# A change to a kernel

A Trainium2 kernel in Tile for eight cores. Each change is traced through the code before it is run; then its result is given, and at the end why.

## The inputs

From the reference program:

~~~python
D_MODEL = 1024
BATCH = 1
SEQ = 512
DEPTH = 1
CHUNK = 64
N_META = 16
PAD_FRONT = CHUNK - N_META
SSD_EXPAND = 2
SSD_INNER = SSD_EXPAND * D_MODEL
SSD_HEAD_DIM = 64
SSD_HEADS = SSD_INNER // SSD_HEAD_DIM
SSD_GROUPS = 8
SSD_HPG = SSD_HEADS // SSD_GROUPS
SSD_STATE = 128
SSD_CONV = 4
SSD_GN = SSD_GROUPS * SSD_STATE
SSD_XBC = SSD_INNER + 2 * SSD_GN
POOL_WIDTH = D_MODEL
POOL_WINDOWS = (2, 4, 8, 16)
POOL_GROUPS = len(POOL_WINDOWS)
POOL_GROUP_DIM = POOL_WIDTH // POOL_GROUPS
N_BRANCH = 2
COL_Z = 0
COL_XBC = COL_Z + SSD_INNER
COL_DT = COL_XBC + SSD_XBC
COL_POOL = COL_DT + SSD_HEADS
COL_GATE = COL_POOL + POOL_WIDTH
IN_COLS = COL_GATE + N_BRANCH * D_MODEL
N_EXPERTS = 16
N_EXPERT_GROUPS = 4
EXPERTS_PER_GROUP = N_EXPERTS // N_EXPERT_GROUPS
TOP_K = 2
D_EXPERT = 512
DN_ALPHA = (2.0 * DEPTH) ** 0.25
DN_BETA = (8.0 * DEPTH) ** -0.25
LN_EPS = 1e-5
RMS_EPS = 1e-5
kernel_name = "hybrid_ssd_pool_moe_deepnorm"
~~~

The reference program's inputs, by name, type and shape, before any split over the cores:

~~~text
x: bfloat16 [1, 512, 1024]
meta_tokens: bfloat16 [16, 1024]
ln_in_g: bfloat16 [1024]
ln_in_b: bfloat16 [1024]
w_router: bfloat16 [1024, 16]
w_in: bfloat16 [1, 1024, 9248]
conv_w: bfloat16 [1, 4, 4096]
conv_b: bfloat16 [1, 4096]
dt_bias: bfloat16 [1, 32]
a_log: bfloat16 [1, 32]
d_skip: bfloat16 [1, 32]
ssd_norm_w: bfloat16 [1, 2048]
w_ssd_out: bfloat16 [1, 2048, 1024]
w_pool: bfloat16 [1, 4, 256, 256]
pool_scale: bfloat16 [1, 1024]
b_gate: bfloat16 [1, 2048]
w_out: bfloat16 [1, 1024, 1024]
ln1_g: bfloat16 [1, 1024]
ln1_b: bfloat16 [1, 1024]
w_exp_gate: bfloat16 [1, 16, 1024, 512]
w_exp_up: bfloat16 [1, 16, 1024, 512]
w_exp_down: bfloat16 [1, 16, 512, 1024]
ln2_g: bfloat16 [1, 1024]
ln2_b: bfloat16 [1, 1024]
~~~

## The kernel

This version passes the check below. Parts that the changes do not touch are left out, as marked.

~~~python
import numpy as np
import ml_dtypes
from concourse import mybir
import concourse.bass as bass
F32 = mybir.dt.float32
BF = mybir.dt.bfloat16
U32 = mybir.dt.uint32
I32 = mybir.dt.int32
ALU = mybir.AluOpType
ACT = mybir.ActivationFunctionType
AX = mybir.AxisListType
G8 = [list(range(8))]
COL_Z, COL_X, COL_B, COL_C = 0, 2048, 4096, 5120
COL_DT, COL_POOL, COL_GATE = 6144, 6176, 7200
ALPHA = 2.0 ** 0.25
EPS = 1e-5
CAP = 96
WINDOWS = (2, 4, 8, 16)
def input_shard_spec():
    a8 = ("core_a", "core_b", "hbm")
    return {
        "dt_bias": (None, a8),
# ... lines 23 to 31 left out
    }
def bc(ap, axis, n):
    shape = list(ap.shape)
    shape[axis] = n
    return ap.broadcast_to(shape)
def _consts():
    k = np.arange(128)
    ident = np.eye(128)
# ... lines 40 to 47 left out
    avg = 0.5 * pair
    dif = ident - 0.5 * pair
# ... lines 50 to 63 left out
def kernel(tc, ins, outs):
    nc = tc.nc
    V, S, T, P, SP = nc.vector, nc.scalar, nc.tensor, nc.gpsimd, nc.sync
# ... lines 67 to 72 left out
    def nosync(a, b):
        tc.add_manual_dep(a.ins, b.ins.name, mybir.DependencyInfo(mybir.DependencyClass.NoSync, mybir.DependencyReason.DATA), reason="order")
    def coll(dst, src, stream=None, **kw):
        with tc.collective(replica_groups=G8, shared_outs=[dst], sems=1, stream=stream) as cc:
            inc = cc.remote_dma_broadcast_einops(dst, src, remote_sem=cc.sems[0], **kw)
            cc.wait_inc(cc.sems[0], inc, acquire=[dst])
# ... lines 79 to 81 left out
    ):
        cst = kp.tile([128, 1536], BF, name="cst")
        ident, triu, tris, iota, avg, dif = (cst[:, i * 128:(i + 1) * 128] for i in range(6))
        sel = cst[:, 768:1536].rearrange("p (i t) -> p i t", i=4)
        eps = kp.tile([128, 1], F32, name="eps")
        V.memset(eps[:], EPS)
        ones = kp.tile([128, 128], BF, name="ones")
        V.memset(ones[:], 1.0)
        wssd = wp.tile([128, 16, 1024], BF, name="wssd")
        wout = wp.tile([128, 8, 1024], BF, name="wout")
        wg = [wp.tile([128, 8, 512], BF, name=f"wg{e}") for e in range(2)]
        wu = [wp.tile([128, 8, 512], BF, name=f"wu{e}") for e in range(2)]
        wd = [wp.tile([128, 4, 1024], BF, name=f"wd{e}") for e in range(2)]
        wr = wp.tile([128, 8, 16], BF, name="wr")
        own = kp.tile([128, 512], BF, name="own")
        YA = kp.tile([128, 8, 2, 64], BF, name="YA")
        GA = kp.tile([128, 8, 3, 64], BF, name="GA")
        g1p = kp.tile([128, 8, 64], F32, name="g1p")
        hown = kp.tile([128, 512], F32, name="hown")
        hhi = kp.tile([128, 512], BF, name="hhi")
        hlo = kp.tile([128, 512], BF, name="hlo")
        mTz = kp.tile([128, 8, 192], BF, name="mTz")
        mhalf = kp.tile([128, 1], F32, name="mhalf")
        V.memset(mhalf[:], -0.5)
        warmz = kp.tile([128, 512], BF, name="warmz")
        P.memset(warmz[:], 0.0)
        avgf = kp.tile([128, 128], F32, name="avgf")
        diff = kp.tile([128, 128], F32, name="diff")
        def rstd(dst, var, p):
            P.tensor_scalar(out=dst[:p], in0=var, scalar1=EPS, scalar2=None, op0=ALU.add)
            P.tensor_tensor(out=dst[:p], in0=dst[:p], in1=mhalf[:p], op=ALU.pow)
        lnexps = []
        def warm(pool, tag, n, after=None, rhs=None):
            wt = pool.tile([128, 512], F32, name=tag, bufs=1)
            for _ in range(n):
                m = T.matmul(wt[:], lhsT=warmz[:, 0:128], rhs=warmz[:] if rhs is None else rhs, start=True, stop=True)
                if after is not None:
                    nosync(m, after)
        def ln_stats(xx, p, pool, tag, after=None):
            st = pool.tile([128, 2, 6], F32, name=f"st{tag}")
            mv = pool.tile([128, 2], F32, name=f"mv{tag}")
            rs = pool.tile([128, 1], F32, name=f"rs{tag}")
            for j in range(2):
                b = V.bn_stats(out=st[:p, j, :], in_=xx[:p, j * 512:(j + 1) * 512])
                if after is not None:
                    nosync(b, after)
            V.bn_aggr(out=mv[:p, :], in_=st[:p].rearrange("p a b -> p (a b)"))
            lnexps.append(S.activation(out=rs[:p], in_=mv[:p, 1:2], func=ACT.Ln, bias=eps[:p, 0:1]))
            lnexps.append(S.activation(out=rs[:p], in_=rs[:p], func=ACT.Exp, scale=-0.5))
            return mv, rs
        def split(src, hi, lo, eng):
            eng.tensor_scalar(out=hi[:], in0=src, scalar1=ALPHA, scalar2=None, op0=ALU.mult)
            V.scalar_tensor_tensor(out=lo[:], in0=src, scalar=ALPHA, in1=hi[:], op0=ALU.mult, op1=ALU.subtract)
        def ln_half(xx, pool, ps, pname, tag, after=None, table=None):
            st = pool.tile([128, 6], F32, name=f"st{tag}")
            mv = pool.tile([128, 2], F32, name=f"mv{tag}")
            ms = pool.tile([128, 3], F32, name=f"ms{tag}")
            vv = pool.tile([128, 1], F32, name=f"vv{tag}")
            rs = pool.tile([128, 1], F32, name=f"rs{tag}")
            b = V.bn_stats(out=st[:], in_=xx)
            if after is not None:
                nosync(b, after)
            V.bn_aggr(out=mv[:], in_=st[:])
            pp = ps.tile([128, 3], F32, name=pname, bufs=1)
            T.matmul(pp[:, 0:2], lhsT=avgf[:], rhs=mv[:], start=True, stop=True)
            T.matmul(pp[:, 2:3], lhsT=diff[:], rhs=mv[:, 0:1], start=True, stop=True)
            V.tensor_copy(out=ms[:], in_=pp[:])
            V.scalar_tensor_tensor(out=vv[:], in0=ms[:, 2:3], scalar=ms[:, 2:3], in1=ms[:, 1:2], op0=ALU.mult, op1=ALU.add)
            if table is None:
                rstd(rs, vv[:], 128)
            else:
                for q in (S.activation(out=rs[:], in_=vv[:], func=ACT.Ln, bias=eps[:, 0:1]),
                          S.activation(out=rs[:], in_=rs[:], func=ACT.Exp, scale=-0.5)):
                    nosync(q, table)
            return ms, rs
        with tc.sbuf_pool(name="pa", bufs=1) as pa, tc.psum_pool(name="psA", bufs=1) as ps:
            xt = {i: pa.tile([128, 1024], BF, name=f"x{i}") for i in range(5)}
# ... lines 159 to 163 left out
            wDt = pa.tile([128, 8, 4], BF, name="wDt")
            prow = pa.tile([8, 512], BF, name="prow")
            lrow = pa.tile([16, 128], BF, name="lrow")
            hp = pa.tile([128, 3, 4], BF, name="hp")
            pmat = pa.tile([128, 3, 128], BF, name="pmat")
            wpl2 = pa.tile([128, 2, 128], BF, name="wpl2")
            prow2 = pa.tile([8, 512], BF, name="prow2")
# ... lines 171 to 176 left out
            for i in (1, 2, 3):
                SP.dma_start(out=xt[i][:], in_=x[i * 128 - 16:i * 128 + 112, :])
            S.dma_start(out=lrow[0:8, :], in_=ins["ln_in_g"].rearrange("(k p) -> k p", p=128))
            S.dma_start(out=lrow[8:16, :], in_=ins["ln_in_b"].rearrange("(k p) -> k p", p=128))
            S.dma_start(out=xt[4][0:16], in_=x[496:512, :])
            nle = S.preload_act_table_set("natural_log_exp_and_others")
# ... lines 183 to 191 left out
            SP.dma_start(out=wX[:, :, 384:512], in_=w_in[:, :, bass.ds(pid_sp * 128 + COL_C, 128)])
            SP.dma_start(out=hp[:, 0, :], in_=bc(ins["dt_bias"], 0, 128))
            SP.dma_start(out=hp[:, 1, :], in_=bc(ins["a_log"], 0, 128))
            SP.dma_start(out=wDt[:], in_=w_in[:, :, bass.ds(pid_sp * 4 + COL_DT, 4)], allow_slow_non_contiguous=True)
            SP.dma_start(out=prow[4:5, 0:256], in_=ins["conv_b"][:, bass.ds(pid_sp * 256, 256)])
            for q in range(2):
                SP.dma_start(out=prow[4:5, 256 + q * 128:384 + q * 128], in_=ins["conv_b"][:, bass.ds(pid_sp * 128 + 2048 + q * 1024, 128)])
            SP.dma_start(out=cst[:, 128:768], in_=c_dram[:, 128:768])
            for h in range(2):
                SP.dma_start(out=own[h * 64:(h + 1) * 64, :], in_=x[bass.ds(pid_sp * 64, 64), h * 512:(h + 1) * 512])
            SP.dma_start(out=wr[:], in_=ins["w_router"].rearrange("(k p) c -> p k c", p=128))
            l1row = kp.tile([16, 128], BF, name="l1row")
            SP.dma_start(out=l1row[0:8, :], in_=ins["ln1_g"][0].rearrange("(k p) -> k p", p=128))
            SP.dma_start(out=l1row[8:16, :], in_=ins["ln1_b"][0].rearrange("(k p) -> k p", p=128))
            SP.dma_start(out=wZ, in_=w_in[:, :, bass.ds(pid_sp * 256 + COL_Z, 256)])
            SP.dma_start(out=wGt, in_=w_in[:, :, bass.ds(pid_sp * 256 + COL_GATE, 256)])
            SP.dma_start(out=hp[:, 2, :], in_=bc(ins["d_skip"], 0, 128))
            SP.dma_start(out=prow2[0:1, 0:256], in_=ins["ssd_norm_w"][:, :])
            SP.dma_start(out=prow2[0:1, 256:512], in_=ins["b_gate"][:, :])
            SP.dma_start(out=prow2[1:2, 0:128], in_=ins["pool_scale"][:, :])
            SP.dma_start(out=cst[:, 768:1536], in_=c_dram[:, 768:1536])
            lnp = {}
            for n in ("ln_in_g", "ln_in_b"):
                lnp[n] = kp.tile([128, 512], BF, name=n)
                src = ins[n].rearrange("(h c) -> h c", h=2) if len(ins[n].shape) == 1 else ins[n].rearrange("o (h c) -> (o h) c", h=2)
                for h in range(2):
                    SP.dma_start(out=lnp[n][h * 64:(h + 1) * 64, :], in_=bc(src[h:h + 1, :], 0, 64))
            SP.dma_start(out=pmat[:], in_=p_dram[bass.ds(pid_sp, 1)].rearrange("o p (a t) -> (o p) a t", a=3))
            for q in range(4):
                SP.dma_start(out=wssd[:, q * 4:(q + 1) * 4, :], in_=ins["w_ssd_out"][0].rearrange("(k p) c -> p k c", p=128)[:, q * 4:(q + 1) * 4, :])
            for n in ("ln1_g", "ln1_b", "ln2_g", "ln2_b"):
                lnp[n] = kp.tile([128, 512], BF, name=n)
                src = ins[n].rearrange("(h c) -> h c", h=2) if len(ins[n].shape) == 1 else ins[n].rearrange("o (h c) -> (o h) c", h=2)
                for h in range(2):
                    SP.dma_start(out=lnp[n][h * 64:(h + 1) * 64, :], in_=bc(src[h:h + 1, :], 0, 64))
            for q in range(2):
                SP.dma_start(out=wout[:, q * 4:(q + 1) * 4, :], in_=ins["w_out"][0].rearrange("(k p) c -> p k c", p=128)[:, q * 4:(q + 1) * 4, :])
            def load_half(dst, src, q, n):
                SP.dma_start(out=dst[:, q * n:(q + 1) * n, :], in_=src.rearrange("(k p) c -> p k c", p=128)[:, q * n:(q + 1) * n, :])
# ... lines 231 to 236 left out
            cwf = pa.tile([128, 4, 8], F32, name="cwf")
            cwf2 = pa.tile([128, 4, 8], F32, name="cwf2")
            hbg = pa.tile([128, 2], F32, name="hbg")
            gb = pa.tile([128, 2, 8], F32, name="gb")
            dg = pa.tile([128, 2, 4, 128], BF, name="dg")
            hT = pa.tile([128, 8, 528], BF, name="hT")
            xraw = pa.tile([128, 4, 532], BF, name="xraw")
            V.memset(xraw[:, :, 0:3], 0.0)
            xbc = pa.tile([128, 4, 528], BF, name="xbc")
            gate = pa.tile([128, 3, 512], BF, name="gate")
            zs = pa.tile([128, 4, 256], BF, name="zs")
            pl = pa.tile([128, 5, 128], BF, name="pl")
            wC = pa.tile([128, 8, 128], BF, name="wC")
            warm(ps, "py", 7)
            def load_gb(after):
                pl_ = ps.tile([128, 16], BF, name="py", bufs=1)
                T.transpose(pl_[:], lrow[:], ident[:16, :16])
                nosync(V.tensor_copy(out=gb[:].rearrange("p a k -> p (a k)"), in_=pl_[:]), after)
            halves = ((0, 256), (256, 272))
            def evac_ln(k, o, n, src):
                if n == 256 and k >= 4:
                    S.activation(out=hT[:, k, o:o + n], in_=src, func=ACT.Identity, scale=gb[:, 0, k:k + 1], bias=gb[:, 1, k:k + 1])
                else:
                    V.tensor_scalar(out=hT[:, k, o:o + n], in0=src, scalar1=gb[:, 0, k:k + 1], scalar2=gb[:, 1, k:k + 1], op0=ALU.mult, op1=ALU.add)
            def pool_weights():
                for c in range(2):
                    pp = ps.tile([128, 8, 128], BF, name="mm", bufs=2)
                    for k in range(8):
                        T.transpose(pp[:, k, :], wPl[:, k, c * 128:(c + 1) * 128], ident)
                    S.activation(out=wPT[:, c], in_=pp[:], func=ACT.Copy)
                for q in range(2):
                    pp = ps.tile([128, 4, 128], F32, name="mm", bufs=2)
                    for k in range(4):
                        for c in range(2):
                            T.matmul(pp[:, k, :], lhsT=wPT[:, c, q * 4 + k, :], rhs=wpl2[:, c, :], start=c == 0, stop=c == 1)
                    S.activation(out=wC[:, q * 4:(q + 1) * 4, :], in_=pp[:], func=ACT.Copy)
            for hf in range(2):
                if hf:
                    pool_weights()
                pts = [ps.tile([128, 4, 256], BF, name="A", bufs=2) for _ in range(2)]
                for i in ((0, 1), (2, 3, 4))[hf]:
                    p = 16 if i == 4 else 128
                    mv, rs = ln_stats(xt[i], p, pa, f"a{i}", xlast if hf else None)
                    xn = pa.tile([128, 1024], BF, name="xn", bufs=2)
                    xop = V.tensor_scalar(out=xn[:p], in0=xt[i][:p], scalar1=mv[:p, 0:1], scalar2=rs[:p, 0:1], op0=ALU.subtract, op1=ALU.mult)
                    if i == 1:
                        xlast = xop
                    if i == 4:
                        pm = ps.tile([128, 8, 16], BF, name="sm", bufs=1)
                        for k in range(8):
                            T.transpose(pm[:, k, :], xn[:16, k * 128:(k + 1) * 128], ident[:16, :16])
                    else:
                        for k in range(8):
                            T.transpose(pts[k // 4][:, k % 4, (i % 2) * 128:(i % 2 + 1) * 128], xn[:, k * 128:(k + 1) * 128], ident)
                if hf == 0:
                    load_gb(xlast)
                for k in (0, 4, 1, 5, 2, 6, 3, 7):
                    evac_ln(k, hf * 256, 256, pts[k // 4][:, k % 4, :])
            mt = pa.tile([128, 8, 16], F32, name="sq", bufs=1)
            V.tensor_tensor(out=mt[:], in0=pm[:], in1=bc(gb[:, 0, :].unsqueeze(2), 2, 16), op=ALU.mult)
            V.tensor_tensor(out=hT[:, :, 512:528], in0=mt[:], in1=bc(gb[:, 1, :].unsqueeze(2), 2, 16), op=ALU.add)
            pc_ = ps.tile([128, 4, 8], BF, name="sm", bufs=1)
            for j in range(4):
                T.transpose(pc_[:, j, :], prow[:, j * 128:(j + 1) * 128], ident[:8, :8])
            V.tensor_copy(out=cwf[:], in_=pc_[:])
            for j in range(2):
                for k in range(4):
                    P.tensor_scalar(out=dg[:, j, k, :], in0=ident, scalar1=cwf[:, j + 2, k:k + 1], scalar2=None, op0=ALU.mult)
            hpf = pa.tile([128, 3, 4], F32, name="hpf")
            V.tensor_copy(out=hpf[:], in_=hp[:])
            dgD = pa.tile([128, 4, 128], BF, name="dgD")
            for h in range(4):
                P.tensor_scalar(out=dgD[:, h, :], in0=ident, scalar1=hpf[:, 2, h:h + 1], scalar2=None, op0=ALU.mult)
            dtp = ps.tile([128, 5, 4], F32, name="sm", bufs=1)
            for hf in range(2):
# ... lines 312 to 316 left out
                for j in range(4):
                    pmm = ps.tile([128, 512], F32, name="mm", bufs=2)
                    for k in range(8):
                        mlast = T.matmul(pmm[:, :n], lhsT=wX[:, k, j * 128:(j + 1) * 128], rhs=hT[:, k, a:a + n], start=k == 0, stop=k == 7)
                    if j % 2:
                        nosync(S.activation(out=xraw[:, j, 3 + a:3 + a + n], in_=pmm[:, :n], func=ACT.Copy), lnexps[-1])
                    else:
                        nosync(V.tensor_copy(out=xraw[:, j, 3 + a:3 + a + n], in_=pmm[:, :n]), xop)
            identf = kp.tile([128, 128], F32, name="identf")
            V.tensor_copy(out=identf[:], in_=ident)
            l1p = ps.tile([128, 16], BF, name="py", bufs=1)
            T.transpose(l1p[:], l1row[:], ident[:16, :16])
            gb1 = pa.tile([128, 2, 8], BF, name="gb1")
            V.tensor_copy(out=gb1[:].rearrange("p a k -> p (a k)"), in_=l1p[:])
            gwr = kp.tile([128, 8, 16], F32, name="gwr")
            V.tensor_tensor(out=gwr[:], in0=wr[:], in1=bc(gb1[:, 0, :].unsqueeze(2), 2, 16), op=ALU.mult)
            pcc = ps.tile([64, 2, 16], F32, name="py", bufs=1)
            for a in range(2):
                for k in range(8):
                    T.matmul(pcc[:, a, :], lhsT=bc(gb1[:, a, k:k + 1], 1, 64), rhs=wr[:, k, :], start=k == 0, stop=k == 7)
            cc12 = kp.tile([64, 2, 16], F32, name="cc12")
            V.tensor_scalar(out=cc12[:, 0, :], in0=pcc[:, 0, :], scalar1=-1.0, scalar2=None, op0=ALU.mult)
            V.tensor_copy(out=cc12[:, 1, :], in_=pcc[:, 1, :])
            V.tensor_copy(out=avgf[:], in_=avg)
            V.tensor_copy(out=diff[:], in_=dif)
            ms, rs = ln_half(own[:], pa, ps, "py", "o")
            V.scalar_tensor_tensor(out=hown[:], in0=own[:], scalar=ms[:, 0:1], in1=lnp["ln_in_g"][:], op0=ALU.subtract, op1=ALU.mult)
            V.scalar_tensor_tensor(out=hown[:], in0=hown[:], scalar=rs[:, 0:1], in1=lnp["ln_in_b"][:], op0=ALU.mult, op1=ALU.add)
            split(hown[:], hhi, hlo, V)
            exps = []
            nA = pa.tile([128, 4], F32, name="nA")
            exps.append(S.activation(out=nA[:], in_=hpf[:, 1, :], func=ACT.Exp))
            raw = pa.tile([128, 5, 4], F32, name="raw")
            V.tensor_tensor(out=raw[:], in0=dtp[:], in1=bc(hpf[:, 0, :].unsqueeze(1), 1, 5), op=ALU.add)
            ab = pa.tile([128, 5, 4], F32, name="ab")
            S.activation(out=ab[:], in_=raw[:], func=ACT.Abs)
            exps.append(S.activation(out=ab[:], in_=ab[:], func=ACT.Exp, scale=-1.0))
            exps.append(S.activation(out=ab[:], in_=ab[:], func=ACT.Ln, bias=1.0))
            dt = pa.tile([128, 5, 4], F32, name="dt")
            V.scalar_tensor_tensor(out=dt[:], in0=raw[:], scalar=0.0, in1=ab[:], op0=ALU.max, op1=ALU.add)
            dA = pa.tile([128, 5, 4], F32, name="dA")
            V.scalar_tensor_tensor(out=dA[:], in0=dt[:], scalar=-1.0, in1=bc(nA[:].unsqueeze(1), 1, 5), op0=ALU.mult, op1=ALU.mult)
            dAb = pa.tile([128, 5, 4], BF, name="dAb")
            V.memset(dAb[:], 0.0)
            V.tensor_copy(out=dAb[:, 0:4, :], in_=dA[:, 0:4, :])
            V.tensor_copy(out=dAb[:16, 4, :], in_=dA[:16, 4, :])
            pe = ps.tile([128, 3, 20], F32, name="pq", bufs=1)
            for q, m in enumerate((triu, tris, ones[:])):
                T.matmul(pe[:, q, :], lhsT=m, rhs=dAb[:].rearrange("p a b -> p (a b)"), start=True, stop=True)
            ea = pa.tile([128, 3, 5, 4], F32, name="ea")
            exps.append(S.activation(out=ea[:].rearrange("p a b c -> p a (b c)"), in_=pe[:], func=ACT.Exp))
            dtde = pa.tile([128, 5, 4], F32, name="dtde")
            V.tensor_tensor(out=dtde[:], in0=dt[:], in1=ea[:, 1], op=ALU.mult)
            dec = pa.tile([128, 4, 4, 128], BF, name="dec")
            for ci in range(4):
                R = pa.tile([128, 4, 128], BF, name="R", bufs=2)
                for h in range(4):
                    V.tensor_scalar(out=R[:, h, :], in0=triu, scalar1=dA[:, ci, h:h + 1], scalar2=None, op0=ALU.mult)
                psg = ps.tile([128, 512], F32, name="pq", bufs=1)
                T.matmul(psg[:], lhsT=tris, rhs=R[:].rearrange("p a b -> p (a b)"), start=True, stop=True)
                exps.append(S.activation(out=dec[:, ci].rearrange("p a b -> p (a b)"), in_=psg[:], func=ACT.Exp))
                P.tensor_tensor(out=dec[:, ci], in0=dec[:, ci], in1=bc(triu.unsqueeze(1), 1, 4), op=ALU.mult)
            exps += lnexps
            for q in exps:
# ... lines 381 to 384 left out
            pc_ = ps.tile([128, 4, 8], BF, name="sm", bufs=1)
            for j in range(4):
                T.transpose(pc_[:, j, :], prow2[:, j * 128:(j + 1) * 128], ident[:8, :8])
            V.tensor_copy(out=cwf2[:], in_=pc_[:])
            V.tensor_scalar(out=hbg[:], in0=cwf2[:, 2:4, 0], scalar1=0.5, scalar2=None, op0=ALU.mult)
            sils = []
            def silu(**kw):
                sils.append(S.activation(func=ACT.Silu, **kw))
                nosync(sils[-1], sil)
            cacc = {}
            for hf in range(2):
                a, n = halves[hf]
                for j in range(2):
                    acc = pa.tile([128, 272], F32, name="cacc", bufs=4)
                    V.tensor_scalar(out=acc[:, :n], in0=xraw[:, j, a:a + n], scalar1=cwf[:, j, 0:1], scalar2=None, op0=ALU.mult)
                    for k in range(1, 4):
                        V.scalar_tensor_tensor(out=acc[:, :n], in0=xraw[:, j, a + k:a + k + n], scalar=cwf[:, j, k:k + 1], in1=acc[:, :n], op0=ALU.mult, op1=ALU.add)
                    cacc[j, hf] = acc
            for i in (4, 0, 1, 2, 3):
                p = 16 if i == 4 else 128
                t0 = 0 if i == 4 else 16 + i * 128
                pmm = ps.tile([128, 512], F32, name="mm", bufs=2)
                for k in range(8):
                    T.matmul(pmm[:p, 0:128], lhsT=hT[:, k, t0:t0 + p], rhs=wC[:, k, :], start=k == 0, stop=k == 7)
                if i % 2:
                    S.activation(out=pl[:p, i, :], in_=pmm[:p, 0:128], func=ACT.Copy)
                else:
                    V.tensor_copy(out=pl[:p, i, :], in_=pmm[:p, 0:128])
            for hf in range(2):
                a, n = halves[hf]
                for j in (2, 0, 1, 3):
                    if j < 2:
                        silu(out=xbc[:, j, a:a + n], in_=cacc[j, hf][:, :n], bias=cwf[:, j, 4:5])
                        continue
                    pmm = ps.tile([128, 512], F32, name="mm", bufs=2)
                    for k in range(4):
                        T.matmul(pmm[:, :n], lhsT=dg[:, j - 2, k, :], rhs=xraw[:, j, a + k:a + k + n], start=k == 0, stop=k == 3)
                    silu(out=xbc[:, j, a:a + n], in_=pmm[:, :n], bias=cwf[:, j, 4:5])
            YT = pa.tile([128, 2, 512], BF, name="YT")
            prevs = []
            fr = {}
            def front(ci):
                p = 16 if ci == 4 else 128
                t0 = 0 if ci == 4 else 16 + ci * 128
                px = ps.tile([128, 384], BF, name="A", bufs=2)
                for j in range(3):
                    T.transpose(px[:p, j * 128:(j + 1) * 128], xbc[:, j, t0:t0 + p], ident)
                xb = pa.tile([128, 384], BF, name="xb", bufs=5)
                S.activation(out=xb[:p], in_=px[:p], func=ACT.Copy)
                x4 = xb[:p, 0:256].rearrange("s (h q) -> s h q", h=4)
                if ci < 4:
                    pcb = ps.tile([128, 128], F32, name="pq", bufs=1)
                    T.matmul(pcb[:], lhsT=xbc[:, 2, t0:t0 + 128], rhs=xbc[:, 3, t0:t0 + 128], start=True, stop=True)
                    cbm = pa.tile([128, 128], BF, name="cbm", bufs=2)
                    S.activation(out=cbm[:], in_=pcb[:], func=ACT.Copy)
                if ci != 3:
                    xe = pa.tile([128, 4, 64], BF, name="xe", bufs=2)
                    V.tensor_tensor(out=xe[:p], in0=x4, in1=bc(dtde[:p, ci, :].unsqueeze(2), 2, 64), op=ALU.mult)
                    pst = ps.tile([128, 4, 64], F32, name="sm", bufs=1)
                    T.matmul(pst[:].rearrange("p a b -> p (a b)"), lhsT=xb[:p, 256:384], rhs=xe[:p].rearrange("p a b -> p (a b)"), start=True, stop=True)
                    new = pa.tile([128, 4, 64], BF, name="prev", bufs=4)
                    if not prevs:
                        V.tensor_copy(out=new[:], in_=pst[:])
                    else:
                        tmp = pa.tile([128, 4, 64], F32, name="tmp", bufs=2)
                        V.tensor_tensor(out=tmp[:], in0=prevs[-1][:], in1=bc(ea[:, 2, ci, :].unsqueeze(2), 2, 64), op=ALU.mult)
                        V.tensor_tensor(out=new[:], in0=pst[:], in1=tmp[:], op=ALU.add)
                    prevs.append(new)
                if ci < 4:
                    M = pa.tile([128, 4, 128], BF, name="M", bufs=3)
                    V.tensor_tensor(out=M[:], in0=dec[:, ci], in1=bc(cbm[:].unsqueeze(1), 1, 4), op=ALU.mult)
                    xd = pa.tile([128, 4, 64], BF, name="xd", bufs=3)
                    P.tensor_tensor(out=xd[:], in0=x4, in1=bc(dt[:, ci, :].unsqueeze(2), 2, 64), op=ALU.mult)
                    fr[ci] = (xb, xd, M)
            def zproj(i):
                t0 = 16 + i * 128
                pmm = ps.tile([128, 512], F32, name="mm", bufs=2)
                for k in range(8):
                    T.matmul(pmm[:, 0:256], lhsT=hT[:, k, t0:t0 + 128], rhs=wZ[:, k, :], start=k == 0, stop=k == 7)
                silu(out=zs[:, i, :], in_=pmm[:, 0:256])
            def back(ci):
                xb, xd, M = fr[ci]
                t0 = 16 + ci * 128
                pof = ps.tile([128, 4, 64], F32, name="pq", bufs=1)
                T.matmul(pof[:].rearrange("p a b -> p (a b)"), lhsT=xbc[:, 3, t0:t0 + 128], rhs=prevs[ci][:].rearrange("p a b -> p (a b)"), start=True, stop=True)
                yo = pa.tile([128, 4, 64], BF, name="yo", bufs=2)
                V.tensor_tensor(out=yo[:], in0=pof[:], in1=bc(ea[:, 0, ci, :].unsqueeze(2), 2, 64), op=ALU.mult)
                py = ps.tile([128, 4, 64], F32, name="py", bufs=1)
                T.matmul(py[:].rearrange("p a b -> p (a b)"), lhsT=ident, rhs=yo[:].rearrange("p a b -> p (a b)"), start=True, stop=False)
                for h in range(4):
                    T.matmul(py[:, h, :], lhsT=dgD[:, h, :], rhs=xb[:, h * 64:(h + 1) * 64], start=False, stop=False)
                    last = T.matmul(py[:, h, :], lhsT=M[:, h, :], rhs=xd[:, h, :], start=False, stop=h == 3)
                yg = pa.tile([128, 256], F32, name="yg", bufs=2)
                V.tensor_tensor(out=yg[:], in0=py[:].rearrange("p a b -> p (a b)"), in1=zs[:, ci, :], op=ALU.mult)
                sq = pa.tile([128, 256], BF, name="sq", bufs=1)
                ss = pa.tile([128, 1], F32, name="ss", bufs=2)
                S.activation(out=sq[:], in_=yg[:], func=ACT.Square, scale=1.0 / 16, accum_out=ss[:])
                rstd(ss, ss[:], 128)
                yn = pa.tile([128, 256], BF, name="yn", bufs=2)
                V.tensor_scalar(out=yn[:], in0=yg[:], scalar1=ss[:, 0:1], scalar2=None, op0=ALU.mult)
                pyt = ps.tile([128, 2, 128], BF, name="yt", bufs=1)
                for j in range(2):
                    T.transpose(pyt[:, j, :], yn[:, j * 128:(j + 1) * 128], ident)
                for j in range(2):
                    S.activation(out=YT[:, j, ci * 128:(ci + 1) * 128], in_=pyt[:, j, :], func=ACT.Copy, scale=cwf2[:, j, 0:1])
# ... lines 490 to 503 left out
            for j in range(2):
                pmm = ps.tile([128, 512], F32, name="mm", bufs=2)
                for k in range(8):
                    g = T.matmul(pmm[:], lhsT=wGt[:, k, j * 128:(j + 1) * 128], rhs=hT[:, k, 16:528], start=k == 0, stop=k == 7)
                    if j:
                        nosync(g, lastb)
                th = pa.tile([128, 512], BF, name="th", bufs=2)
                tanh = S.activation(out=th[:], in_=pmm[:], func=ACT.Tanh, scale=0.5, bias=hbg[:, j:j + 1])
                nosync(tanh, sil)
                sils.append(tanh)
                V.tensor_scalar(out=gate[:, j, :], in0=th[:], scalar1=0.5, scalar2=0.5, op0=ALU.mult, op1=ALU.add)
            pmm = ps.tile([128, 512], F32, name="mm", bufs=2)
            for i in range(4):
                r = slice(i * 128, (i + 1) * 128)
                T.matmul(pmm[:, r], lhsT=pl[:, i, :], rhs=pmat[:, 0, :], start=True, stop=False)
                if i:
                    T.matmul(pmm[:, r], lhsT=pl[:, i - 1, :], rhs=pmat[:, 1, :], start=False, stop=True)
                else:
                    T.matmul(pmm[:, r], lhsT=pl[:16, 4, :], rhs=pmat[:16, 2, :], start=False, stop=True)
            V.tensor_scalar(out=gate[:, 2, :], in0=pmm[:], scalar1=cwf2[:, 0, 1:2], scalar2=None, op0=ALU.mult)
            nle2 = S.preload_act_table_set("natural_log_exp_and_others")
            for q in sils:
                nosync(nle2, q)
            coll(YA[:], YT[:], rearrange="R p j (S t) -> S p R j t")
# ... lines 528 to 532 left out
        with tc.sbuf_pool(name="pb", bufs=1) as pb, tc.psum_pool(name="ps3", bufs=1) as ps:
            V.tensor_tensor(out=g1p[:].rearrange("p (r j) t -> p r j t", j=2), in0=GA[:, 4:8, 0:2, :], in1=GA[:, :, 2, :].rearrange("p (r j) t -> p r j t", j=2), op=ALU.mult)
            pw = ps.tile([128, 512], F32, name="b1", bufs=1)
            T.matmul(pw[:], lhsT=ident, rhs=hhi[:], start=True, stop=False)
            yfirst = T.matmul(pw[:], lhsT=ident, rhs=hlo[:], start=False, stop=False)
            for q in range(2):
                py = ps.tile([128, 4, 64], F32, name=("b0", "b2")[q], bufs=1)
                for m in range(4):
                    for kt in range(16):
                        T.matmul(py[:, m, :], lhsT=wssd[:, kt, (q * 4 + m) * 128:(q * 4 + m + 1) * 128], rhs=YA[:, kt // 2, kt % 2, :], start=kt == 0, stop=kt == 15)
                mtmp = pb.tile([128, 4, 64], F32, name="mtmp", bufs=2)
                V.tensor_tensor(out=mtmp[:].rearrange("p (r j) t -> p r j t", j=2), in0=py[:].rearrange("p (r j) t -> p r j t", j=2), in1=GA[:, 2 * q:2 * q + 2, 0:2, :], op=ALU.mult)
                V.tensor_tensor(out=mTz[:, q * 4:(q + 1) * 4, 64:128], in0=mtmp[:], in1=g1p[:, q * 4:(q + 1) * 4, :], op=ALU.add)
            for k in range(8):
                for h in range(2):
                    T.matmul(pw[:], lhsT=mTz[:, k, 64 - 64 * h:192 - 64 * h], rhs=wout[:, k, h * 512:(h + 1) * 512], start=False, stop=h == 1 and k == 7)
            r1 = pb.tile([128, 512], F32, name="r1")
            pt = ps.tile([128, 4, 128], F32, name="b0", bufs=1)
            r1T = pb.tile([128, 4, 128], F32, name="r1T")
            pr = ps.tile([64, 16], F32, name="b4", bufs=1)
            ms1, rs1 = ln_half(pw[:], pb, ps, "b3", "l1", table=nle2)
            S.activation(out=r1[:], in_=pw[:], func=ACT.Copy)
            for k in range(4):
                T.transpose(pt[:, k, :], r1[:, k * 128:(k + 1) * 128], identf[:])
            S.activation(out=r1T[:].rearrange("p a b -> p (a b)"), in_=pt[:].rearrange("p a b -> p (a b)"), func=ACT.Copy)
            for k in range(8):
                T.matmul(pr[:], lhsT=r1T[:, k % 4, (k // 4) * 64:(k // 4 + 1) * 64], rhs=gwr[:, k, :], start=k == 0, stop=k == 7)
            h1b = pb.tile([128, 512], BF, name="h1b")
            lt = pb.tile([128, 512], F32, name="lt")
            H = pb.tile([128, 4, 2, 512], BF, name="H")
            V.scalar_tensor_tensor(out=lt[:], in0=pw[:], scalar=ms1[:, 0:1], in1=lnp["ln1_g"][:], op0=ALU.subtract, op1=ALU.mult)
            V.scalar_tensor_tensor(out=h1b[:], in0=lt[:], scalar=rs1[:, 0:1], in1=lnp["ln1_b"][:], op0=ALU.mult, op1=ALU.add)
            with tc.collective(replica_groups=G8, shared_outs=[H[:]], sems=1, stream="h") as cc:
                inc = 0
# ... lines 567 to 570 left out
            lg = pb.tile([64, 16], F32, name="lg")
            V.scalar_tensor_tensor(out=lg[:], in0=cc12[:, 0, :], scalar=ms1[:64, 0:1], in1=pr[:], op0=ALU.mult, op1=ALU.add)
            V.scalar_tensor_tensor(out=lg[:], in0=lg[:], scalar=rs1[:64, 0:1], in1=cc12[:, 1, :], op0=ALU.mult, op1=ALU.add)
            mxv = pb.tile([64, 1], F32, name="mxv")
            V.tensor_reduce(out=mxv[:], in_=lg[:], axis=AX.X, op=ALU.max, negate=True)
            sc = pb.tile([64, 16], F32, name="sc")
            esm = S.activation(out=sc[:], in_=lg[:], func=ACT.Exp, bias=mxv[:, 0:1])
            s4 = sc[:].rearrange("t (g e) -> t g e", e=4)
            hi = pb.tile([64, 4, 2], F32, name="hi")
            tp = pb.tile([64, 4, 3], F32, name="tp")
            V.tensor_tensor(out=hi[:], in0=s4[:, :, 0:2], in1=s4[:, :, 2:4], op=ALU.max)
            V.tensor_tensor(out=tp[:, :, 0:2], in0=s4[:, :, 0:2], in1=s4[:, :, 2:4], op=ALU.add)
            V.tensor_tensor(out=tp[:, :, 2], in0=hi[:, :, 0], in1=hi[:, :, 1], op=ALU.add)
            gs = pb.tile([64, 8], F32, name="gs")
            V.memset(gs[:], -1.0)
            V.tensor_reduce(out=gs[:, 0:4], in_=tp[:], axis=AX.X, op=ALU.max)
            m8 = pb.tile([64, 8], F32, name="m8")
            i8 = pb.tile([64, 8], U32, name="i8")
            V.max(out=m8[:], in_=gs[:])
            V.max_index(out=i8[:], in_max=m8[:], in_values=gs[:])
            ing = pb.tile([64, 4, 4], F32, name="ing")
            V.tensor_scalar(out=ing[:], in0=bc(iota[:64, 0:4].unsqueeze(2), 2, 4), scalar1=i8[:, 0:1], scalar2=1.0, op0=ALU.is_equal, op1=ALU.subtract)
            msk = pb.tile([64, 16], F32, name="msk")
            V.scalar_tensor_tensor(out=msk[:], in0=ing[:].rearrange("t a b -> t (a b)"), scalar=4.0, in1=sc[:], op0=ALU.mult, op1=ALU.add)
            m8b = pb.tile([64, 8], F32, name="m8b")
            i8b = pb.tile([64, 8], U32, name="i8b")
            V.max(out=m8b[:], in_=msk[:])
            V.max_index(out=i8b[:], in_max=m8b[:], in_values=msk[:])
            if2 = pb.tile([64, 2], F32, name="if2")
            V.tensor_copy(out=if2[:], in_=i8b[:, 0:2])
            den = pb.tile([64, 1], F32, name="den")
            V.tensor_tensor(out=den[:], in0=m8b[:, 0:1], in1=m8b[:, 1:2], op=ALU.add)
            V.reciprocal(out=den[:], in_=den[:])
            w2 = pb.tile([64, 2], F32, name="w2")
            V.tensor_scalar(out=w2[:], in0=m8b[:, 0:2], scalar1=den[:, 0:1], scalar2=None, op0=ALU.mult)
            oh = pb.tile([64, 16], F32, name="oh")
            V.tensor_scalar(out=oh[:], in0=iota[:64, 0:16], scalar1=if2[:, 0:1], scalar2=w2[:, 0:1], op0=ALU.is_equal, op1=ALU.mult)
            oh2 = pb.tile([64, 16], F32, name="oh2")
            V.tensor_scalar(out=oh2[:], in0=iota[:64, 0:16], scalar1=if2[:, 1:2], scalar2=w2[:, 1:2], op0=ALU.is_equal, op1=ALU.mult)
            cmb = pb.tile([64, 8, 2], F32, name="cmb")
            V.tensor_tensor(out=cmb[:].rearrange("t s e -> t (s e)"), in0=oh[:], in1=oh2[:], op=ALU.add)
            CB = pb.tile([128, 4, 2], F32, name="CB")
            coll(CB[:], cmb[:], rearrange="R (i a) S e -> S (R a) i e", sizes={"i": 4, "a": 16})
# ... lines 614 to 616 left out
            h1hi = pb.tile([128, 512], BF, name="h1hi")
            h1lo = pb.tile([128, 512], BF, name="h1lo")
            split(h1b[:], h1hi, h1lo, P)
            pf = ps.tile([128, 512], F32, name="b1", bufs=1)
# ... lines 621 to 623 left out
            mb = pb.tile([128, 4, 2], BF, name="mb")
            V.tensor_single_scalar(out=mb[:], in_=CB[:], scalar=0.0, op=ALU.is_gt)
            pp2 = ps.tile([128, 4, 2], F32, name="b3", bufs=1)
# ... lines 627 to 629 left out
            pos = pb.tile([128, 4, 2], F32, name="pos")
            V.tensor_tensor(out=pos[:], in0=pp2[:], in1=mb[:], op=ALU.mult)
            V.tensor_scalar(out=pos[:], in0=pos[:], scalar1=-1.0, scalar2=None, op0=ALU.add)
            pc = ps.tile([128, 2], F32, name="b3", bufs=1)
# ... lines 634 to 636 left out
            cnt = pb.tile([128, 1], F32, name="cnt")
            V.tensor_reduce(out=cnt[:], in_=pc[:], axis=AX.X, op=ALU.max)
            cnti = pb.tile([1, 1], I32, name="cnti")
            V.tensor_copy(out=cnti[:], in_=cnt[0:1, :])
            part = pb.tile([128, 4, 2, 512], BF, name="part")
            sil_moe = []
            def moe_round(r):
                Gm = pb.tile([128, 4, 2, CAP], BF, name="Gm")
                Gc = pb.tile([128, 4, 2, CAP], BF, name="Gc")
                ps_r = pos
                if r:
                    ps_r = pb.tile([128, 4, 2], F32, name="posr")
# ... lines 649 to 652 left out
                xg = pb.tile([128, 8, 2 * CAP], BF, name="xg")
                for k in range(8):
                    pg = ps.tile([128, 512], F32, name="mm", bufs=2)
# ... lines 656 to 665 left out
                for e in range(2):
                    pgt = ps.tile([128, 512], F32, name=("mm", "b0")[e], bufs=(2, 1)[e])
# ... lines 668 to 670 left out
                    sg = pb.tile([128, 4 * CAP], BF, name="sg", bufs=2)
# ... lines 672 to 674 left out
                    pu = ps.tile([128, 512], F32, name=("mm", "b2")[e], bufs=(2, 1)[e])
# ... lines 676 to 680 left out
                    a = pb.tile([128, 4, CAP], BF, name="a", bufs=2)
                    V.tensor_tensor(out=a[:].rearrange("p f s -> p (f s)"), in0=pu[:, 0:4 * CAP], in1=sg[:], op=ALU.mult)
                    acts.append(a)
                Sm = pb.tile([CAP, 2, 4, 128], BF, name="Sm")
                for e in range(2):
                    psT = ps.tile([CAP, 4, 128], BF, name="wm", bufs=1)
# ... lines 687 to 690 left out
                for e in range(2):
                    y = pb.tile([CAP, 1024], BF, name="y", bufs=2)
                    for h in range(2):
                        pd = ps.tile([CAP, 512], F32, name=("mm", ("b0", "b2")[h])[e], bufs=(2, 1)[e])
# ... lines 695 to 701 left out
                for h in range(2):
                    for i in range(4):
                        pd = ps.tile([128, 512], F32, name=("mm", "mm", "b0", "b2")[i], bufs=(2, 2, 1, 1)[i])
# ... lines 705 to 719 left out
            RC = pb.tile([128, 4, 2, 512], BF, name="RC")
# ... lines 721 to 729 left out
            fo = pb.tile([128, 512], BF, name="fo")
            V.scalar_tensor_tensor(out=lt[:], in0=pf[:], scalar=ms2[:, 0:1], in1=lnp["ln2_g"][:], op0=ALU.subtract, op1=ALU.mult)
            V.scalar_tensor_tensor(out=fo[:], in0=lt[:], scalar=rs2[:, 0:1], in1=lnp["ln2_b"][:], op0=ALU.mult, op1=ALU.add)
            FO = pb.tile([128, 8, 512], BF, name="FO")
# ... lines 734 to 737 left out
~~~

## The check

Each version is built for the chip and then run in the instruction-level simulator with its race detector on. The run must end, and the outputs must be finite and agree with the reference within bounds. A version can fail by a data race, a semaphore race, a deadlock, NaN or inf, wrong values, a read of memory that it has not written, or a refusal by the build. The simulator fills memory that was never written with NaN and refuses most reads of bytes that still belong to an earlier tile. Tile gives a tile its slot at its first write; tiles of one tag take their slots in the order in which the code first writes them, while other ready work may be reordered; a deadlock over slots is found when the kernel is built.

## Change 1, to the kernel above

~~~diff
--- before.py
+++ after.py
@@ -322,27 +322,6 @@
                         nosync(S.activation(out=xraw[:, j, 3 + a:3 + a + n], in_=pmm[:, :n], func=ACT.Copy), lnexps[-1])
                     else:
                         nosync(V.tensor_copy(out=xraw[:, j, 3 + a:3 + a + n], in_=pmm[:, :n]), xop)
-            identf = kp.tile([128, 128], F32, name="identf")
-            V.tensor_copy(out=identf[:], in_=ident)
-            l1p = ps.tile([128, 16], BF, name="py", bufs=1)
-            T.transpose(l1p[:], l1row[:], ident[:16, :16])
-            gb1 = pa.tile([128, 2, 8], BF, name="gb1")
-            V.tensor_copy(out=gb1[:].rearrange("p a k -> p (a k)"), in_=l1p[:])
-            gwr = kp.tile([128, 8, 16], F32, name="gwr")
-            V.tensor_tensor(out=gwr[:], in0=wr[:], in1=bc(gb1[:, 0, :].unsqueeze(2), 2, 16), op=ALU.mult)
-            pcc = ps.tile([64, 2, 16], F32, name="py", bufs=1)
-            for a in range(2):
-                for k in range(8):
-                    T.matmul(pcc[:, a, :], lhsT=bc(gb1[:, a, k:k + 1], 1, 64), rhs=wr[:, k, :], start=k == 0, stop=k == 7)
-            cc12 = kp.tile([64, 2, 16], F32, name="cc12")
-            V.tensor_scalar(out=cc12[:, 0, :], in0=pcc[:, 0, :], scalar1=-1.0, scalar2=None, op0=ALU.mult)
-            V.tensor_copy(out=cc12[:, 1, :], in_=pcc[:, 1, :])
-            V.tensor_copy(out=avgf[:], in_=avg)
-            V.tensor_copy(out=diff[:], in_=dif)
-            ms, rs = ln_half(own[:], pa, ps, "py", "o")
-            V.scalar_tensor_tensor(out=hown[:], in0=own[:], scalar=ms[:, 0:1], in1=lnp["ln_in_g"][:], op0=ALU.subtract, op1=ALU.mult)
-            V.scalar_tensor_tensor(out=hown[:], in0=hown[:], scalar=rs[:, 0:1], in1=lnp["ln_in_b"][:], op0=ALU.mult, op1=ALU.add)
-            split(hown[:], hhi, hlo, V)
             exps = []
             nA = pa.tile([128, 4], F32, name="nA")
             exps.append(S.activation(out=nA[:], in_=hpf[:, 1, :], func=ACT.Exp))
@@ -396,9 +375,10 @@
                 a, n = halves[hf]
                 for j in range(2):
                     acc = pa.tile([128, 272], F32, name="cacc", bufs=4)
-                    V.tensor_scalar(out=acc[:, :n], in0=xraw[:, j, a:a + n], scalar1=cwf[:, j, 0:1], scalar2=None, op0=ALU.mult)
+                    E = (V, P)[j]
+                    E.tensor_scalar(out=acc[:, :n], in0=xraw[:, j, a:a + n], scalar1=cwf[:, j, 0:1], scalar2=None, op0=ALU.mult)
                     for k in range(1, 4):
-                        V.scalar_tensor_tensor(out=acc[:, :n], in0=xraw[:, j, a + k:a + k + n], scalar=cwf[:, j, k:k + 1], in1=acc[:, :n], op0=ALU.mult, op1=ALU.add)
+                        E.scalar_tensor_tensor(out=acc[:, :n], in0=xraw[:, j, a + k:a + k + n], scalar=cwf[:, j, k:k + 1], in1=acc[:, :n], op0=ALU.mult, op1=ALU.add)
                     cacc[j, hf] = acc
             for i in (4, 0, 1, 2, 3):
                 p = 16 if i == 4 else 128
@@ -421,6 +401,7 @@
                         T.matmul(pmm[:, :n], lhsT=dg[:, j - 2, k, :], rhs=xraw[:, j, a + k:a + k + n], start=k == 0, stop=k == 3)
                     silu(out=xbc[:, j, a:a + n], in_=pmm[:, :n], bias=cwf[:, j, 4:5])
             YT = pa.tile([128, 2, 512], BF, name="YT")
+            ynlast = []
             prevs = []
             fr = {}
             def front(ci):
@@ -481,7 +462,7 @@
                 S.activation(out=sq[:], in_=yg[:], func=ACT.Square, scale=1.0 / 16, accum_out=ss[:])
                 rstd(ss, ss[:], 128)
                 yn = pa.tile([128, 256], BF, name="yn", bufs=2)
-                V.tensor_scalar(out=yn[:], in0=yg[:], scalar1=ss[:, 0:1], scalar2=None, op0=ALU.mult)
+                ynlast[:] = [V.tensor_scalar(out=yn[:], in0=yg[:], scalar1=ss[:, 0:1], scalar2=None, op0=ALU.mult)]
                 pyt = ps.tile([128, 2, 128], BF, name="yt", bufs=1)
                 for j in range(2):
                     T.transpose(pyt[:, j, :], yn[:, j * 128:(j + 1) * 128], ident)
@@ -521,6 +502,27 @@
                 else:
                     T.matmul(pmm[:, r], lhsT=pl[:16, 4, :], rhs=pmat[:16, 2, :], start=False, stop=True)
             V.tensor_scalar(out=gate[:, 2, :], in0=pmm[:], scalar1=cwf2[:, 0, 1:2], scalar2=None, op0=ALU.mult)
+            identf = kp.tile([128, 128], F32, name="identf")
+            V.tensor_copy(out=identf[:], in_=ident)
+            l1p = ps.tile([128, 16], BF, name="sm", bufs=1)
+            T.transpose(l1p[:], l1row[:], ident[:16, :16])
+            gb1 = pa.tile([128, 2, 8], BF, name="gb1")
+            V.tensor_copy(out=gb1[:].rearrange("p a k -> p (a k)"), in_=l1p[:])
+            gwr = kp.tile([128, 8, 16], F32, name="gwr")
+            V.tensor_tensor(out=gwr[:], in0=wr[:], in1=bc(gb1[:, 0, :].unsqueeze(2), 2, 16), op=ALU.mult)
+            pcc = ps.tile([64, 2, 16], F32, name="sm", bufs=1)
+            for a in range(2):
+                for k in range(8):
+                    T.matmul(pcc[:, a, :], lhsT=bc(gb1[:, a, k:k + 1], 1, 64), rhs=wr[:, k, :], start=k == 0, stop=k == 7)
+            cc12 = kp.tile([64, 2, 16], F32, name="cc12")
+            V.tensor_scalar(out=cc12[:, 0, :], in0=pcc[:, 0, :], scalar1=-1.0, scalar2=None, op0=ALU.mult)
+            V.tensor_copy(out=cc12[:, 1, :], in_=pcc[:, 1, :])
+            V.tensor_copy(out=avgf[:], in_=avg)
+            V.tensor_copy(out=diff[:], in_=dif)
+            ms, rs = ln_half(own[:], pa, ps, "sm", "o", ynlast[0])
+            V.scalar_tensor_tensor(out=hown[:], in0=own[:], scalar=ms[:, 0:1], in1=lnp["ln_in_g"][:], op0=ALU.subtract, op1=ALU.mult)
+            V.scalar_tensor_tensor(out=hown[:], in0=hown[:], scalar=rs[:, 0:1], in1=lnp["ln_in_b"][:], op0=ALU.mult, op1=ALU.add)
+            split(hown[:], hhi, hlo, V)
             nle2 = S.preload_act_table_set("natural_log_exp_and_others")
             for q in sils:
                 nosync(nle2, q)
@@ -533,8 +535,6 @@
         with tc.sbuf_pool(name="pb", bufs=1) as pb, tc.psum_pool(name="ps3", bufs=1) as ps:
             V.tensor_tensor(out=g1p[:].rearrange("p (r j) t -> p r j t", j=2), in0=GA[:, 4:8, 0:2, :], in1=GA[:, :, 2, :].rearrange("p (r j) t -> p r j t", j=2), op=ALU.mult)
             pw = ps.tile([128, 512], F32, name="b1", bufs=1)
-            T.matmul(pw[:], lhsT=ident, rhs=hhi[:], start=True, stop=False)
-            yfirst = T.matmul(pw[:], lhsT=ident, rhs=hlo[:], start=False, stop=False)
             for q in range(2):
                 py = ps.tile([128, 4, 64], F32, name=("b0", "b2")[q], bufs=1)
                 for m in range(4):
@@ -545,7 +545,10 @@
                 V.tensor_tensor(out=mTz[:, q * 4:(q + 1) * 4, 64:128], in0=mtmp[:], in1=g1p[:, q * 4:(q + 1) * 4, :], op=ALU.add)
             for k in range(8):
                 for h in range(2):
-                    T.matmul(pw[:], lhsT=mTz[:, k, 64 - 64 * h:192 - 64 * h], rhs=wout[:, k, h * 512:(h + 1) * 512], start=False, stop=h == 1 and k == 7)
+                    T.matmul(pw[:], lhsT=mTz[:, k, 64 - 64 * h:192 - 64 * h], rhs=wout[:, k, h * 512:(h + 1) * 512], start=h == 0 and k == 0, stop=h == 1 and k == 7)
+                if k == 4:
+                    T.matmul(pw[:], lhsT=ident, rhs=hhi[:], start=False, stop=False)
+                    T.matmul(pw[:], lhsT=ident, rhs=hlo[:], start=False, stop=False)
             r1 = pb.tile([128, 512], F32, name="r1")
             pt = ps.tile([128, 4, 128], F32, name="b0", bufs=1)
             r1T = pb.tile([128, 4, 128], F32, name="r1T")
~~~

### Trace

1. Hunks in order.
   - Hunk 1 removes the router preparation and own-row layer norm (identf, l1p, gb1, gwr, pcc, cc12, avgf, diff, ln_half, hown, split). Their PSUM tiles used tag "py".
   - Hunk 2 sets `E = (V, P)[j]`, so the conv accumulation for j=1 runs on GpSimd: acc (tag "cacc", 4 slots), xraw, cwf.
   - Hunks 3 and 4 add the list `ynlast`, which holds the last yn instruction of back().
   - Hunk 5 re-inserts the removed block after the gate[:, 2] write, with tag "sm" and `ynlast[0]` passed as `after`.
   - Hunk 6 removes the two ident matmuls that opened the pw group, and the name yfirst.
   - Hunk 7 sets start on k=0, h=0 of the wout loop and adds the hhi/hlo matmuls after k=4.

2. Removed block: does anything between the old and new places read its products? The printed lines from `exps = []` to `gate[:, 2, :]` read, among others, nA, hpf, dtp, triu, tris, ones, xraw, wC, hT, cwf, cwf2, zs, ident, dgD, pl and pmat. None of identf, gb1, gwr, cc12, avgf, diff, hown, hhi or hlo appears. First printed reads: avgf and diff in the moved ln_half, directly after their two copies; hhi in the second op of the moved `split`; hlo in the second phase's k=4; identf at `T.transpose(pt...)`; gwr at pr; cc12 at lg. All lie at or after the new place. Lines 381 to 384 and 490 to 503 are left out and not guessed at.

3. Scope. The block is still at the indentation of `with tc.sbuf_pool(name="pa"...)`, before `nle2` and `coll(YA...)`, so pa and ps are open. gb1 and ln_half's small tiles live in pa; identf, gwr, cc12, hown, hhi and hlo live in kp and outlast it. Shapes and names are unchanged, so no SBUF total changes.

4. PSUM tag "sm", one slot. Write order in the code: pm (i=4), pc_ from prow, dtp, pc_ from prow2, then the pst tiles of front(), then l1p, pcc and ln_half's pp. Is each predecessor released without needing its successor? pst is read by the V op writing `new`, which depends on nothing in the new block. l1p is read by the gb1 copy. pcc is read by the two cc12 ops. pp is read by `V.tensor_copy(out=ms[:], in_=pp[:])`. pcc needs gb1, which is made from l1p and stored in SBUF, so l1p can be freed first. The chain goes forward only.

5. Bank count in psA: py 1, A 2, mm 2, sm 1, pq 1, yt 1, which is 8 of 8. The moved tiles are at most 128 B per partition (pcc: 2*16*4) and fit the padded bank. Tag "py" still has the warm tile, pl_ and back's py. No growth.

6. Inside ln_half, pp takes two matmuls, columns 0:2 and 2:3, each start=True in one bank. The second clears the bits of the first. Does that lose data? The Trainium skill says first_mm clears bits, not data, and nothing accumulates onto columns 0:2 afterwards, so both values stand.

7. `ynlast[0]`: is the list filled? It is assigned inside back(). The printed gate loop uses `nosync(g, lastb)`, a name that no other printed line defines, so back's results are expected from lines 490 to 503, before the use. The edge runs from yn to bn_stats, both on VectorE. yn depends on yg, ss, py and zs; none depends on own's statistics. No cycle.

8. Conv on GpSimd, j=1, hf=0: a=0, n=256. `E.tensor_scalar` writes acc[:, :256] from xraw[:, 1, 0:256]. Then k=1, 2, 3 read xraw at 1:257, 2:258 and 3:259 with cwf[:, 1, k:k+1] and acc. hf=1: a=256, n=272, last read 259:531 of 532 columns. In bounds. Columns 0:3 come from the V.memset; columns 3 to 530 come from the projection copies at 3+a:3+a+n, that is 3:259 and 259:531. All are written.

9. Memory legality: xraw (BF), acc (F32) and cwf (F32) are all SBUF, and the Trainium skill bars GpSimd only from PSUM. A `[P, 1]` pointer scalar on GpSimd already occurs in the dg and dgD lines. The open point is the opcode: no other printed line issues `scalar_tensor_tensor` on P, and `split` takes an engine for its first op yet hard-codes V for the second. Is the opcode refused on Pool? The Trainium skill does not say. This stays open as a builder risk; no printed line shows a refusal.

10. Ordering of the GpSimd chain: each step reads acc from the step before, in the same partitions. The Trainium skill says each Q7 core serves its own 16 partitions, so the cross-core stale-read case does not arise; the semaphores are Tile's. The silu reads `cacc[j, hf]` by tracked dependency. Four tiles are made for four slots, so no slot is reused.

11. The pw group: first matmul k=0, h=0, start=True, lhsT mTz[:, 0, 64:192] (128 columns), rhs 512 columns. It writes all 128 partitions by 512 columns, so every element is overwritten and every bit set. h=1 uses 0:128 with start=False. At k=4, after h=0 and h=1, ident@hhi and ident@hlo add with start=False. The last trip k=7, h=1 has stop=True; no second start occurs. The sum has the same terms: 16 wout products plus two ident terms, in a different fp32 order, which is small beside the BF operands.

12. Is there another group in pw's bank? The q loop uses b0 and b2, and pw is b1, so py's starts clear other banks. TensorE completes matmuls in program order, per the Trainium skill. If the scheduler moved the ident matmuls, they still write pw, so tracked write-after-write order keeps them behind the k=0 start.

13. mTz pads at 0:64 and 128:192 are zeroed in unprinted lines, and the old matmuls read them equally. The new start matmul reads columns 128:192, which puts that pad on partitions 64 to 127; the old code's k=0, h=0 read the same slice.

14. The name yfirst: no printed line reads it after removal. Left-out lines after it cannot be checked.

15. Weighing. Data flow, slots, banks and accumulation flags all close. The riskiest new access is the four Pool `scalar_tensor_tensor` steps per tile; their memory side closes by the all-SBUF operands of step 9, while their acceptance as an opcode is not settled by a printed line. The forecast is a pass; a refusal by the build is the first alternative.

Verdict before the run: it passes the check (chance of passing: 57 in 100).

### Result

The version was refused by the build.

~~~text
ValueError: I-616: Engine Pool is invalid for TensorScalarPtr instruction. Must be DVE. A scalar_tensor_tensor runs only on the Vector engine (DVE), and the compiler refuses the program. Use nc.vector.scalar_tensor_tensor
~~~

## Trying a fix

Step 9 found it and left it open: the message's Pool is `E` at j=1, TensorScalarPtr is `E.scalar_tensor_tensor` at k=1 to 3. A repair needs Pool opcodes already printed: `tensor_scalar` multiply, then `tensor_tensor` add, with an F32 product tile. No other printed line repeats the slip.

~~~diff
--- before.py
+++ after.py
@@ -379,5 +379,10 @@
                     E.tensor_scalar(out=acc[:, :n], in0=xraw[:, j, a:a + n], scalar1=cwf[:, j, 0:1], scalar2=None, op0=ALU.mult)
                     for k in range(1, 4):
-                        E.scalar_tensor_tensor(out=acc[:, :n], in0=xraw[:, j, a + k:a + k + n], scalar=cwf[:, j, k:k + 1], in1=acc[:, :n], op0=ALU.mult, op1=ALU.add)
+                        if j:
+                            prod = pa.tile([128, 272], F32, name="xn", bufs=2)
+                            P.tensor_scalar(out=prod[:, :n], in0=xraw[:, j, a + k:a + k + n], scalar1=cwf[:, j, k:k + 1], scalar2=None, op0=ALU.mult)
+                            P.tensor_tensor(out=acc[:, :n], in0=acc[:, :n], in1=prod[:, :n], op=ALU.add)
+                        else:
+                            V.scalar_tensor_tensor(out=acc[:, :n], in0=xraw[:, j, a + k:a + k + n], scalar=cwf[:, j, k:k + 1], in1=acc[:, :n], op0=ALU.mult, op1=ALU.add)
                     cacc[j, hf] = acc
             for i in (4, 0, 1, 2, 3):
~~~

Both Pool forms already occur in the printed kernel, so the refusal should go. The product takes 1088 of the 2048 bytes of an `xn` slot, whose printed readers, the layer norm transposes, come before the convolution, so the SBUF total does not grow. Six products pass through two slots in order. The left-out lines could still read `yfirst` or leave `ynlast` empty, which the refusal may have hidden. A pass is likelier. Chance of passing: 85 in 100.

The patched version passed the check.

The run confirms that the refusal is gone and that no second fault lay behind it for the check; the patched version was not run on a chip. The patch cures the fault. Channel block j=1 stays on Pool, but each of its six fused steps becomes two instructions, and the products now wait for `xn` slots. "A repair needs Pool opcodes" is too strong: VectorE would also accept the step. "Already printed" holds for the two instructions but not for the add: the printed `P.tensor_tensor` lines use only `ALU.pow` and `ALU.mult`, and it is the passing run that shows the build accepts `ALU.add` there. No run tested the moved block or the pw hunks alone.

## Why change 1 failed

The deciding rule comes from the build's message: a scalar_tensor_tensor is accepted on the Vector engine alone, wherever its operands lie. Before the change, both channel blocks issued the multiply-add as `V.scalar_tensor_tensor`, so the rule was met. The `E.tensor_scalar` just before it is not what the message objects to, since P already issues tensor_scalar in the passing kernel's dg and dgD lines.

On a chip. The build refuses this version, so no program exists and nothing reaches a chip.

The trace in hindsight. Step 9 is where the forecast went wrong. It asked "Is the opcode refused on Pool?" and closed with "no printed line shows a refusal"; step 15 called the opcode's acceptance unsettled and still forecast a pass. The printed code held evidence the other way: every printed scalar_tensor_tensor in the first kernel is on V, and `split` takes `eng` for its multiply yet writes `V.scalar_tensor_tensor` for its second op, even when called with P. Step 9 cited part of this and gave it too little weight.

Step 8 checked only the bounds of the reads and that their columns are written, correctly. Step 10 reasoned about the order of a Pool chain that could not be built. The findings of the other steps on the moved block, tag "sm" and the pw group agree with the pass of the patched version, which leaves those parts as the change made them. Step 15 did name refusal as the first alternative, but it miscounted the steps at risk: each Pool tile has one `tensor_scalar` and three `scalar_tensor_tensor` steps, at k=1 to 3, not four of the latter.

To carry over. When a change moves an instruction to another engine, check that the engine accepts that very instruction, not only its operands' memory. A helper that takes an engine for one op but fixes V for scalar_tensor_tensor is a sign that it does not run on Pool.
